# A change to a kernel

A Trainium2 kernel in raw Bass. Each change is traced through the code before it is run; then its result is given, and at the end why.

## The inputs

From the reference program:

~~~python
D_MODEL = 1024
BATCH = 1
SEQ = 256
DEPTH = 2
N_META = 16
BLOCK = 128
PAD = BLOCK - N_META
ROPE_THETA = 10000.0
NORM_EPS = 1e-6
MASK_VALUE = -1e30
MLA_HEADS = 8
MLA_Q_LORA = 256
MLA_KV_LORA = 128
MLA_NOPE = 64
MLA_ROPE = 32
MLA_V = 64
MLA_QK = MLA_NOPE + MLA_ROPE
SB_HEADS = 8
SB_HEAD_DIM = 64
DIFF_HEADS = 4
DIFF_HEAD_DIM = 64
DIFF_V_DIM = 2 * DIFF_HEAD_DIM
N_BRANCHES = 3
MLA_OUT = MLA_HEADS * MLA_V
SB_OUT = SB_HEADS * SB_HEAD_DIM
DIFF_QK = DIFF_HEADS * 2 * DIFF_HEAD_DIM
DIFF_OUT = DIFF_HEADS * DIFF_V_DIM
BRANCH_WIDTH = MLA_OUT + SB_OUT + DIFF_OUT
D_FF = 4 * D_MODEL
IN_SIZES = (MLA_Q_LORA, MLA_KV_LORA, MLA_ROPE,
            SB_OUT, SB_OUT, SB_OUT,
            DIFF_QK, DIFF_QK, DIFF_OUT,
            N_BRANCHES * D_MODEL)
IN_COLS = sum(IN_SIZES)
MOBA_HEAD_DIM = 128
MOBA_HEADS = D_MODEL // (2 * MOBA_HEAD_DIM)
MOBA_BLOCK = 256
MOBA_TOPK = 3
MOBA_QBLOCK = 32
GLA_DV = 128
GLA_HEADS = D_MODEL // (2 * GLA_DV)
GLA_DK = GLA_DV // 2
def setup_inputs(seed=0):
    out = dict(first_inputs(seed))
    for name, value in second_inputs(seed + 1).items():
        if name != "x":
            out[name + "_2"] = value
    return out
def setup_inputs(seed=0):
    import zlib
    import numpy as np
    out = dict(_drawn_inputs(seed))
    spreads = {}
    factors = {'mla_cq_norm_g': 8.0,
     'mla_ckv_norm_g': 6.136,
     'mla_q_norm_g': 8.0,
     'mla_k_norm_g': 7.693,
     'diff_q_norm_g': 3.447,
     'diff_k_norm_g': 3.57,
     'diff_out_norm_g': 3.11,
     'gate_b': 6.011,
     'rpe_bias_2': 10.772,
     'ev_gk_b_2': 8.0,
     'ev_norm_2': 27.923,
     'od_a_log_2': 3.989,
     'od_norm_2': 34.313}
    for name, (base, spread) in spreads.items():
        noise = np.random.default_rng([zlib.crc32(name.encode()), seed]).standard_normal(out[name].shape)
        drawn = base * np.exp(spread * noise) if base else spread * noise
        out[name] = __import__('jax').numpy.asarray(drawn.astype(out[name].dtype))
    for name, factor in factors.items():
        out[name] = (out[name] * factor).astype(out[name].dtype)
    return out
~~~

## The kernel

This version passes the check below. Parts that the changes do not touch are left out, as marked.

~~~python
import math
from contextlib import contextmanager
import numpy as np
import concourse.bass as bass
from concourse import mybir
F32 = mybir.dt.float32
ALU = mybir.AluOpType
ACT = mybir.ActivationFunctionType
AX = mybir.AxisListType.X
P = 128
D = 1024
DC = D // P
SEQ = 256
META = 16
T = META + SEQ
DEPTH = 2
EPS = 1e-6
LN_EPS = 1e-5
NEG = -1e30
TILES = [(0, META), (META, P), (META + P, P)]
Q2, Q1, Q0 = (0, T), (T, META + P), (T + META + P, META)
SW = T + META + P + META
SEGS = [(2, Q2), (1, Q1), (0, Q0)]
MLA_H, NOPE, ROPE, MV, MQK = 8, 64, 32, 64, 96
SB_H, SB_D = 8, 64
DF_H, DF_D = 4, 64
NE, TOPK, NG = 64, 6, 8
ROUTED_SCALE = 2.5
ALPHA = float((2 * DEPTH) ** 0.25)
CH = 64
WSLOT = 2048
BIG = 1e30
GROUP = 32
FOUR, HALVES, MOST = (0, 1, 2, 3), (0, 0, 1, 1), (0, 0, 0, 1)
BODY = (HALVES, FOUR, MOST, MOST, HALVES)
BODIES = 5
UNITS = 1 + len(BODY) * BODIES + 1
# ... lines 38 to 44 stand in the diff
    d = np.maximum(dist, 1).astype(np.float32)
    large = exact + (np.log(d / exact) / math.log(2048 / exact) * 16).astype(np.int32)
    return np.where(dist < exact, dist, np.minimum(large, 31))
def rope_table(d):
    inv = np.exp(-math.log(10000.0) * (2.0 * np.arange(d // 2, dtype=np.float32) / d)).astype(np.float32)
    out = np.zeros((2, P, 3, d // 2), np.float32)
    for t, (t0, n) in enumerate(TILES):
        ang = (np.arange(t0, t0 + n, dtype=np.float32)[:, None] * inv[None]).astype(np.float32)
        out[0, :n, t], out[1, :n, t] = np.cos(ang), np.sin(ang)
    return out
def unit_kind(u):
    return HALVES if u in (0, UNITS - 1) else BODY[(u - 1) % len(BODY)]
def groups():
    n_first, n_most, n_half = 4, 2 * BODIES, 4 * BODIES
    ranks = {"first": iter(range(n_first)), 3: iter(range(n_first, n_first + n_most)),
             2: iter(range(n_first + n_most, n_first + n_most + n_half)), 1: iter(range(n_first + n_most + n_half, NE))}
    out = []
    for u in range(UNITS):
        kind = unit_kind(u)
        rank = {}
        for g, x in enumerate(kind):
            if x not in rank:
                rank[x] = next(ranks["first" if u < 2 else kind.count(x)])
            out.append((u, x, rank[x], g - kind.index(x)))
    return out
def shape_constants():
    c = {}
    i = np.arange(P)
    c["ident"] = np.eye(P)
    c["ones"] = np.ones((P, P))
    am, sm = np.zeros((P, SW)), np.zeros((P, SW))
    rs = np.ones((P, SW))
    for t, (o, w) in SEGS:
        q = TILES[t][0] + i[:, None]
        k = np.arange(w)[None]
        am[:, o:o + w] = k <= q
        sm[:, o:o + w] = k < q
        rs[:, o + w - 1] = 0
    c["causal_add"] = np.where(am > 0, 0.0, NEG)
    c["strict_neg"] = -sm
    c["strict_add"] = np.where(sm > 0, 0.0, NEG)
    c["scan_keep"] = rs
    for n, d in (("mla", ROPE), ("df", DF_D)):
        tab = rope_table(d)
        c[n + "_cos"], c[n + "_sin"] = tab[0].reshape(P, -1), tab[1].reshape(P, -1)
    k = np.arange(2 * P)[None]
    c["mb_add"] = np.concatenate([np.where(k[:, :P] <= i[:, None], 0.0, NEG), np.where(k <= i[:, None] + P, 0.0, NEG)], 1)
    same = (i[:, None] // CH) == (i[None] // CH)
    c["cum"] = same & (i[:, None] <= i[None])
    c["chunk_ones"] = same
    lev = []
    for s in range(6):
        b = 1 << s
        lev.append((i[:, None] // (2 * b) == i[None] // (2 * b)) & (i[:, None] % (2 * b) < b) & (i[None] % (2 * b) >= b))
    by_chunk = lambda m: np.concatenate([m[:CH, :CH], m[CH:, CH:]])
    c["levelT"] = np.concatenate([by_chunk(m) for m in lev], 1)
    c["chunk_cum"], c["chunk_ident"] = by_chunk(c["cum"]), by_chunk(c["ident"])
    c["gla_causalT"] = (i[:, None] % CH) <= np.arange(CH)[None]
    gk = np.ones((P, SEQ))
# ... lines 104 to 125 left out
    at, out = 0, {}
# ... lines 127 to 147 left out
def dense_parts():
    def wide(name, index, c0, n, rows=D, step=256, r0=0):
        return [(name, index, r0, rows, c0 + s * step, step) for s in range(n)]
    parts = []
    for L in range(DEPTH):
# ... lines 153 to 164 left out
    shared = [wide(f"sh_w_{n}_2", L, 0, 1) if n != "down" else wide("sh_w_down_2", L, 0, 1, 256, D)
              for L in range(DEPTH) for n in ("gate", "up", "down")]
# ... lines 167 to 174 left out
UP_AT, DOWN_AT = len(DENSE) - 2 * DEPTH, len(DENSE) - DEPTH
def slot_of(w):
    k, n = w.shape[0] // P, w.shape[1]
    out = np.zeros((P, WSLOT), w.dtype)
    out[:, 0:k * n] = w.reshape(k, P, n).transpose(1, 0, 2).reshape(P, k * n)
    return out
class Done:
    def __init__(self, nc, name, known):
        self.sem, self.n, self.known = nc.alloc_semaphore(name), 0, known.get(name, {})
        self.at, self.turns, self.loop = {}, {}, None
# ... lines 185 to 191 left out
        self.at[what] = self.n
    def of(self, *what):
        return self.known.get(what, 1)
# ... lines 195 to 199 left out
    def turns_of(self, *what):
        return self.known.get(("turns",) + what, 1)
class Ring:
    def __init__(self, mem, depth, ready):
        self.mem, self.depth, self.ready = mem, depth, ready
    def slot(self, n, k, w):
        return self.mem[:, n % self.depth, 0:k * w].rearrange("p (k w) -> p k w", k=k)
    def landed(self, n):
        return self.ready[n % self.depth], 16 * (n // self.depth + 1)
# ... lines 209 to 217 left out
def build(nc, io, out_ap, known):
    te, ve, ac, po, sp = nc.tensor, nc.vector, nc.scalar, nc.gpsimd, nc.sync
# ... lines 220 to 233 left out
    ARENA_N = 19608
    AR = sb("AR", [P, ARENA_N], F32)
    WD, WM = sb("wdense", [P, 4, WSLOT], F32), sb("wmoe", [P, 6, WSLOT], F32)
# ... lines 237 to 239 left out
    dense = Ring(WD, 4, [nc.alloc_semaphore(f"dense_landed{s}") for s in range(4)])
    experts_landed = [[nc.alloc_semaphore(f"experts_landed{r}_{L}") for r in range(RING)] for L in range(DEPTH)]
# ... lines 242 to 245 left out
    EPOCHS = DEPTH + 1
    PES = [Done(nc, f"pe_done{e}", known) for e in range(EPOCHS)]
# ... lines 248 to 250 left out
    dense_at = known.get("dense_at", {})
# ... lines 252 to 259 left out
    def area(at, *dims):
        n = int(np.prod(dims))
        assert at + n <= ARENA_N, (at, n)
# ... lines 263 to 275 left out
    def ps(*what):
        return PS[:, bank_of.get(what, 0), :]
    ident, ones = cst("ident"), cst("ones")
    ONE = EPSC[:, 2:3]
    S = SEQ
# ... lines 281 to 283 left out
    CROW = WM[:, ADA + 2, 0:D]
# ... lines 285 to 298 left out
    GATES = [flat(wm_flat[:, 2 * WSLOT:2 * WSLOT + 12 * T], 12 * T, 12), area(A3, 12, T)]
# ... lines 300 to 318 left out
                       (gla, 1), (moba, 1), (gg, 1), (heads, 1), (gg, 1), (moba, 1), (gg, 1), (heads, 1), (moba, 1), (mv, 1),
                       (moba, 1), (mv, 1), (heads, 1), (mv, 1), (moba, 1), (heads, 1), (mv, 1), (moba, 2))
    def odd_order(ba, qkv, silu, qk, p0, p1, v0, v1, gate, gated, chunks, out):
        return in_turn((ba, 1), (qkv, 2), (ba, 1), (qkv, 1), (p0, 1), (p1, 1), (qkv, 1), (silu, 1), (p0, 1), (qkv, 1), (p0, 1),
                       (p1, 1), (silu, 1), (qkv, 1), (p1, 1), (qkv, 2), (silu, 1), (qkv, 1), (silu, 1), (qkv, 3),
                       (silu, 1), (qkv, 1), (silu, 1), (qkv, 3), (silu, 1), (qkv, 1), (silu, 1), (qk, 1), (qkv, 1), (qk, 1),
                       (qk, 1), (qk, 1), (qkv, 1), (qk, 1), (qk, 1), (qk, 1), (qkv, 1), (qk, 1), (qk, 1), (qk, 1),
                       (qkv, 1), (qk, 1), (qk, 1), (qkv, 1), (p0, 1), (p1, 1), (qkv, 1), (p0, 1), (p1, 1), (qkv, 1),
                       (p0, 1), (p1, 1), (silu, 1), (gate, 1), (silu, 1), (silu, 1),
                       (p0, 1), (p1, 1), (silu, 1), (gate, 1), (p0, 1), (p1, 1), (v0, 1),
                       (p0, 1), (p1, 1), (gate, 1), (p0, 1), (p1, 1), (v1, 1), (gate, 1),
                       (p0, 1), (p1, 1), (gate, 1), (p0, 1), (p1, 1), (gate, 1),
                       (p0, 1), (p1, 1), (gate, 1), (p0, 1), (p1, 1), (gate, 1),
                       (p0, 1), (p1, 1), (gated, 1), (p0, 1), (p1, 1), (gated, 1), (p0, 1), (chunks, 1), (p1, 1),
                       (chunks, 2), (out, 1), (chunks, 2), (out, 1), (chunks, 1), (out, 2), (chunks, 2), (out, 1), (chunks, 1), (out, 2),
                       (chunks, 2), (out, 1), (chunks, 1), (out, 5))
    F, RL = area(0, 32, T), area(32 * T, 8, T)
    SQF = area(0, DC, T)
    WA = [WORK[:, SW * j:SW * (j + 1)] for j in range(8)]
    PT0 = [WORK[:, 8 * SW + j * 656:8 * SW + j * 656 + T] for j in range(2)]
    PT1 = [WORK[:, 8 * SW + j * 656 + T:8 * SW + (j + 1) * 656] for j in range(2)]
    E_MIX, E_MQ, E_MK, E_MV = area(0, DC, S), area(2048, 4, S), area(3072, 4, S), area(4096, 2, 512)
    E_GQ, E_GK, E_GV, E_GG = area(5120, 2, S), area(5632, 2, S), area(6144, 2, 512), area(7168, 4, S)
    E_GL, E_RB, E_RPB, E_BIAS = area(8192, S), area(8448, 4, 512), area(10496, 4, P), area(11008, 4, 384)
    E_PB = [area(12544 + 384 * j, 384) for j in range(2)]
    E_PT = [area(8448 + 384 * j, 384) for j in range(4)]
    E_LG, E_BC, E_KE, E_QE, E_KN = [area(14080 + 512 * j, 2, S) for j in range(5)]
    E_DL, E_KNT, E_OG = area(16640, 2, 4), area(16648, 2, S), area(17160, 4, S)
    E_ATM, E_STA = area(18184, 4, 2, CH), area(18696, 2, P)
    skew = nc.dram_tensor("skew", (P, 4, 512), F32, kind="Internal").ap()
    O_MIX, O_GATE, O_KV, O_QC = area(0, DC, S), area(2048, 8, S), area(4096, 16, S), area(8192, 8, S)
    O_BA, O_BETA, O_GD, O_SP, O_EA = (area(10240, 2, 16), area(10272, 2, 8), area(10288, 2, 8), area(10304, 2, 8),
                                     area(10320, 8))
    O_STATE, O_SMALL = area(10328, 8, P), area(11352, 2, 32)
    O_KEEP = 11416
    O_RAW = [wm_flat[:, 10 * DC * P + j * (S + 3):10 * DC * P + (j + 1) * (S + 3)] for j in range(4)]
    O_TILES = [AR[:, O_KEEP + j * DC * P:O_KEEP + (j + 1) * DC * P] for j in range(8)]
    O_TILES += [wm_flat[:, j * DC * P:(j + 1) * DC * P] for j in range(10)]
    O_SQ = [area(4096 + 512 * j, 8, CH) for j in range(2)]
    CHUNKS = [(0, 0), (0, 1), (1, 0), (1, 1)]
    HALF = [slice(0, CH), slice(CH, P)]
    O_Q, O_K, O_V = area(8192, 4, 8, CH), area(4096, 4, 8, CH), area(6144, 4, 8, CH)
    O_FOURS = [x[:, :, 4 * q:4 * q + 4, :] for x in (O_Q, O_K, O_V) for q in range(2)]
    O_HALVES = [area(4 * S * j, 4, 4, CH) for j in range(2)]
    LN_SQ = area(0, DC, S)
    def odd_tiles(t):
        a = O_TILES[9 * t:9 * t + 9]
        long = [x.rearrange("p (h c) -> p h c", h=8) for x in a[0:6]]
        short = [x[:, 512 * j:512 * j + 512].rearrange("p (h c) -> p h c", h=8) for x in a[6:9] for j in range(2)]
        return long + short
    class At:
        def __init__(self):
            self.at = 0
        def get(self, *dims):
            self.at += int(np.prod(dims))
            return area(self.at - int(np.prod(dims)), *dims)
    ar = At()
    M_SC, M_SE, M_WT = ar.get(2, NE), ar.get(2, 72), ar.get(2, NE)
# ... lines 377 to 383 stand in the diff
    M_KEY, M_CMP, M_COL = ar.get(NE), ar.get(NE), ar.get(16)
    M_MORE, M_BELOW, M_RKO = ar.get(4 * (NU - UNITS)), ar.get(4 * (NU - UNITS)), ar.get(S)
    M_NT, M_EVEN, M_ABOVE = ar.get(2), ar.get(NU - UNITS), ar.get(4)
    M_IX = sb("IX", [P, 2], mybir.dt.uint32)
    M_NUM = ar.get(SEQ)
    M_PM1, M_WC1 = ar.get(2, 4, GROUP), ar.get(2, 4, 2)
    tokens = [nc.dram_tensor(f"tokens{L}", (SEQ, D), F32, kind="Internal").ap() for L in range(DEPTH)]
    tokens_stored = [nc.alloc_semaphore(f"tokens_stored{L}") for L in range(DEPTH)]
# ... lines 392 to 399 stand in the diff
    assert ar.at <= AHEAD - WSLOT, ar.at
    B_GU, B_X, B_D = 4, 5, (6, 7)
    def summed(c):
        return PS[:, c // 2, c % 2 * S:(c % 2 + 1) * S]
    def weights(L, e):
        return [io["experts"][L, e, which] for which in range(3)]
# ... lines 406 to 414 stand in the diff
        return [(2, u, x) for x in sorted(set(kind))]
    LOADS = gate_up_loads(0, unit_kind(0)) + [x for u in range(1, UNITS) for x in
                                              gate_up_loads(u, unit_kind(u)) + down_loads(u - 1, unit_kind(u - 1))]
    LOADS += down_loads(UNITS - 1, unit_kind(UNITS - 1))
    MORE_AT = len(LOADS) - 8
    def weights_at(L, e):
        return [io["experts"][L, bass.ds(e, 1), which].rearrange("o p w -> (o p) w") for which in range(3)]
    @contextmanager
    def repeat(engine, done, n, *what):
        before = done.n
        with engine.Fori(0, n) as i:
            done.loop = what, i
            yield i
            done.loop = None
        done.turns[what] = done.n - before
        if isinstance(n, int):
            done.n = before + n * done.turns[what]
    def tensor_program():
        PE, VE, AC = PES[0], VES[0], ACS[0]
        owed, turn, held = [[] for _ in range(8)], [0], []
        uses = [0]
        def reader(j):
            return (VE, AC)[j % 2]
        def mm(out, lhsT, rhs, start=True, stop=True):
            return te.matmul(out, lhsT, rhs, start=start, stop=stop, skip_group_check=True)
        def transposed(out, src):
            n = src.shape[0]
            return te.matmul(out, src, ident[0:n, 0:n], start=True, stop=True, is_transpose=True, skip_group_check=True)
        def bank(what, *readers):
            while turn[0] % 8 in held:
                turn[0] += 1
            b = turn[0] % 8
            turn[0] += 1
            for done, label in owed[b]:
                te.wait_ge(done.sem, done.of(*label))
            owed[b] = [(done, what) for done in readers]
            assert what not in bank_of, what
            bank_of[what] = b
            return PS[:, b, :]
        def take(k, w):
            n = uses[0]
            uses[0] += 1
            te.wait_ge(*dense.landed(n))
            return dense.slot(n, k, w)
        def used(n=None):
            dense_at[uses[0] - 1 if n is None else n] = (PES.index(PE), PE.n)
        def sum_k(out, lhs, rhs, more=True):
            for j, (a, b) in enumerate(zip(lhs, rhs)):
                m = mm(out, a, b, start=j == 0, stop=j == len(lhs) - 1)
            return m
        def column_sums(what, src, width):
            o = bank(what, AC)
            PE.up(sum_k(o[:, 0:width], [ones] * len(src), src), *what)
        def feature_steps(what, src, kc, width, n_slots, readers, fresh=None):
            for s in range(n_slots):
                n, slot = uses[0], take(kc, 256)
                for j in range(2):
                    label = what + (2 * s + j,)
                    o = bank(label, readers(2 * s + j))
# ... lines 474 to 481 left out
        def token_steps(what, src, kc, tiles, n_slots, readers, step=256, leave=()):
            for s in range(n_slots):
                use, slot = uses[0], take(kc, step)
                for t, (t0, n) in enumerate(tiles):
# ... lines 486 to 499 left out
                    if t == len(tiles) - 1:
                        used(use)
# ... lines 502 to 539 left out
        def first_layer(L):
            lo = META if L == DEPTH - 1 else 0
            o = bank(("x square sums", L), AC)
            for c in range(DC):
                if L == 0:
                    te.wait_ge(AC.sem, AC.of("x squared", c // 4))
                elif c % 2 == 0:
# ... lines 547 to 652 left out
            def branch_steps(br):
                for s in range(2):
                    slot, use = take(4, 512), uses[0] - 1
                    for j in range(4):
# ... lines 657 to 660 left out
                        if j == 3:
                            used(use)
# ... lines 663 to 719 left out
            with repeat(te, PE, 4, "ff1", L) as i:
                for s in range(4):
                    te.wait_ge(dense.ready[(n0 + s) % 4], 16 * ((n0 + s) // 4 + 1) + 16 * i)
                    slot = dense.slot(n0 + s, DC, 256)
# ... lines 724 to 732 left out
            for i in range(4):
                for s in range(4):
                    dense_at[n0 + 4 * i + s] = (0, PE.at[("ff1 used", L, s)] + i * PE.turns[("ff1", L)])
# ... lines 736 to 739 left out
            with repeat(te, PE, 2, "ff2", L) as i:
                for u in range(2):
                    te.wait_ge(VE.sem, VE.of("ff2 added", L, u) - per + per * i)
                    for s in range(4):
                        te.wait_ge(dense.ready[(n0 + s) % 4], 16 * ((n0 + s) // 4 + 1 + u) + 32 * i)
                        slot = dense.slot(n0 + s, DC, 256)
# ... lines 746 to 750 left out
            for i in range(2):
                for u in range(2):
                    for s in range(4):
                        dense_at[n0 + 8 * i + 4 * u + s] = (0, PE.at[("ff2 used", L, u, s)] + i * PE.turns[("ff2", L)])
# ... lines 755 to 1047 left out
        def moe_layer(L):
# ... lines 1049 to 1111 left out
            def first_x(half):
                o = bank(("first x", L, half), AC)
                for c in range(4):
                    for t in range(2):
                        m = mm(o[:, c * P:(c + 1) * P], M_HT[:, t, (4 * half + c) * P:(4 * half + c + 1) * P],
# ... lines 1117 to 1139 left out
            def gather(half, what):
                for c in range(4):
                    m = transposed(PS[:, B_X, c * P:(c + 1) * P], M_XT[:, (4 * half + c) * P:(4 * half + c + 1) * P])
# ... lines 1143 to 1147 left out
            def gate_up(kind, slots, what, fresh=False):
                for g in range(2):
                    w = [slots(g, x).rearrange("p (k w) -> p k w", k=DC) for x in sorted(set(kind))]
                    for k in range(DC):
                        if fresh and g == 0 and k % 4 == 0:
                            te.wait_ge(AC.sem, AC.of("first x", L, k // 4))
                        for at, n, x in spread(kind):
                            m = mm(PS[at:at + n, B_GU, g * 256:(g + 1) * 256], M_XG[:, k, at:at + n], w[x][:, k, :],
# ... lines 1156 to 1159 left out
            def down(kind, slots, what):
                w = [slots(2, x).rearrange("p (k w) -> p k w", k=2) for x in sorted(set(kind))]
                for q in range(2):
                    for f in range(2):
                        for at, n, x in spread(kind):
                            m = mm(PS[at:at + n, B_D[q], :], M_HB[:, f, at:at + n], w[x][:, f, 512 * q:512 * q + 512],
                                   start=f == 0, stop=f == 1)
                    PE.up(m, *what, q)
            def add_up(q, what, first=False):
                for c in range(4):
                    m = mm(summed(4 * q + c), M_YE[:, q, c * P:(c + 1) * P], M_PWT.rearrange("p t s -> p (t s)"), start=first and c % 2 == 0, stop=False)
                PE.up(m, *what, q)
            def turn_hidden(what):
                for f in range(2):
                    m = transposed(PS[:, B_D[0], f * P:(f + 1) * P], M_HM[:, f * P:(f + 1) * P])
                PE.up(m, *what)
            def slots(u, extra=0):
                def slot(which, x):
                    n = LOADS.index((which, u if which < 2 else u - 1, x))
                    te.wait_ge(experts_landed[L][n % RING], 16 * (n // RING + 1) + extra)
                    return ring_slot(n % RING, free)
# ... lines 1181 to 1192 left out
            def shared_down():
                te.wait_ge(shared_down_landed, 16 * (L + 1))
                for c in range(DC):
                    for k in range(2):
                        m = mm(summed(c), SHD[:, k, c * P:(c + 1) * P], M_EX[:, 1, k, :], start=False, stop=False)
                PE.up(m, "shared down", L)
            def unit(what, kind, last, slots, landings, at, u):
# ... lines 1200 to 1210 left out
                if last:
                    te.wait_ge(AC.sem, at(AC, what + ("turned before",)))
                    te.wait_ge(VE.sem, at(VE, what + ("numbers before",)))
                    down(last, slots, what + ("d",))
# ... lines 1215 to 1222 left out
                if last:
# ... lines 1224 to 1228 left out
                if last:
# ... lines 1230 to 1233 left out
                if last:
# ... lines 1235 to 1253 left out
            def last_slot(which, x):
                n = LOADS.index((which, UNITS - 1, x))
                te.wait_ge(experts_landed[L][n % RING], 16 * (n // RING + 1))
                return ring_slot(n % RING, free)
            return turns, lambda: down(HALVES, last_slot, ("last down", L))
        def moe_end(L, turns, last_down):
            te.wait_ge(VE.sem, VE.of("last weights", L))
# ... lines 1261 to 1265 left out
            def last_sums():
                for c in range(DC):
                    if c == 0:
                        te.wait_ge(VE.sem, VE.of("last ye", L))
                    if c == 4:
                        te.wait_ge(AC.sem, AC.of("last ye", L))
                    m = mm(summed(c), M_YE[:, c // 4, c % 4 * P:(c % 4 + 1) * P], M_PWT.rearrange("p t s -> p (t s)"), start=False, stop=c % 2 == 1)
# ... lines 1273 to 1277 left out
        for L in range(DEPTH):
# ... lines 1279 to 1282 left out
        PE, VE, AC = PES[1], VES[1], ACS[1]
# ... lines 1284 to 1286 left out
        PE, VE, AC = PES[2], VES[2], ACS[2]
        moe_end(1, turns, last_down)
    def vector_program():
        PE, VE, AC = PES[0], VES[0], ACS[0]
# ... lines 1291 to 1304 left out
        def even_tokens(what, n_slots, tiles, dst, quarter=None, leave=()):
            for s in range(n_slots):
                for t, (t0, n) in enumerate(tiles):
                    if t in leave:
                        pass
                    elif n == META:
# ... lines 1311 to 1314 left out
                    elif t % 2 == 0:
# ... lines 1316 to 1365 left out
        def ada_part(s, turn, at):
            ve.wait_ge(ada_landed[s], turn)
            for g in range(2):
                w = WM[:, s, D * g:D * g + D]
# ... lines 1370 to 1596 left out
        def layer_norm(what):
            ve.wait_ge(PE.sem, PE.of(what, "sums"))
            own()
            for c in range(DC):
                VE.up(ve.scalar_tensor_tensor(X2[:, c, :], ps(what, "sums")[:, 0:S], -1.0 / D, X2[:, c, :], ALU.mult, ALU.add),
# ... lines 1602 to 1744 left out
        def odd_mixer():
# ... lines 1746 to 1870 left out
            def chunks():
                decayed = odd_tiles(0)[1]
                for n, (t, u) in enumerate(CHUNKS):
# ... lines 1874 to 1884 left out
                    if n < 2:
                        t1, u1 = CHUNKS[n + 1]
                        last = odd_tiles(t1)[0].rearrange("q (h p) c -> q p h c", p=2)[:, :, :, CH * u1 + CH - 1:CH * u1 + CH]
                        own()
                        VE.up(ve.tensor_tensor(decayed.rearrange("q (p h) c -> q p h c", p=2), O_STATE.rearrange("q (p h) c -> q p h c", p=2),
                                               last.broadcast_to([P, 2, 4, P]), ALU.mult))
# ... lines 1891 to 1914 left out
        def moe_layer(L):
# ... lines 1916 to 2020 left out
            ex, hb = M_EX[:, 0], M_EX[:, 1]
# ... lines 2022 to 2057 left out
            def pair(what, p, before, at, u):
# ... lines 2059 to 2065 left out
                VE.up(ve.tensor_tensor(M_HM, M_HM, PS[:, B_GU, 0:256], ALU.mult))
                own()
                VE.up(ve.tensor_tensor(M_HM, M_HM, PS[:, B_GU, 256:512], ALU.mult), *what, "hidden")
# ... lines 2069 to 2072 left out
                if before:
                    for q in range(2):
                        ve.wait_ge(PE.sem, at(PE, what + ("d", q)))
                        VE.up(ve.tensor_copy(M_YE[:, q, :], PS[:, B_D[q], :]), *what, "ye", q)
# ... lines 2077 to 2091 left out
        def moe_end(L, last_weights):
            last_weights()
            VE.mark("last weights", L)
            ve.wait_ge(PE.sem, PE.of("last down", L, 0))
            VE.up(ve.tensor_copy(M_YE[:, 0, :], PS[:, B_D[0], :]), "last ye", L)
# ... lines 2097 to 2108 left out
        for L in range(DEPTH):
            first_layer(L)
        VE.mark("even h")
        for L, q in ((0, 4), (1, 1), (1, 4)):
# ... lines 2113 to 2117 left out
        PE, VE, AC = PES[1], VES[1], ACS[1]
# ... lines 2119 to 2121 left out
        PE, VE, AC = PES[2], VES[2], ACS[2]
        moe_end(1, last_weights)
    def scalar_program():
        PE, VE, AC = PES[0], VES[0], ACS[0]
        Copy, Exp, Ln, Square, Abs, Sigmoid = ACT.Copy, ACT.Exp, ACT.Ln, ACT.Square, ACT.Abs, ACT.Sigmoid
# ... lines 2127 to 2154 left out
        def norm_rope(what, TMt, d, work, L, between=iter(())):
# ... lines 2156 to 2177 left out
        def first_layer(L):
            lo = META if L == DEPTH - 1 else 0
            inverse_root(("x", L), ("x square sums", L), T, D)
# ... lines 2181 to 2294 left out
            inverse_root(("x2", L), ("x2 square sums", L), T - lo, D)
# ... lines 2296 to 2308 left out
        def layer_norm(what, dst, gain, shift, *label):
# ... lines 2310 to 2313 left out
            AC.up(act(ST[:, 0:S], ps(what, "square sums")[:, 0:S], Ln, EPSC[:, 1:2], 1.0 / D), what, "square sums")
# ... lines 2315 to 2334 left out
        def even_mixer():
# ... lines 2336 to 2363 left out
            def gla():
# ... lines 2365 to 2372 left out
                last = E_BC.rearrange("p a (n c) -> p a n c", c=CH)[:, :, :, CH - 1]
                AC.up(act(E_QE, E_BC, Exp))
                AC.up(act(E_KE, E_BC, Exp, scale=-1.0))
                for a in range(2):
                    for n in range(4):
                        AC.up(act(E_KN[:, a, n * CH:(n + 1) * CH], E_BC[:, a, n * CH:(n + 1) * CH], Exp, last[:, a, n:n + 1], -1.0))
                AC.up(act(E_DL, last, Exp), "gate exps")
# ... lines 2380 to 2405 left out
        def odd_mixer():
# ... lines 2407 to 2432 left out
            def silu():
                for j, z in enumerate(fours):
                    if j in (2, 3):
                        ac.wait_ge(VE.sem, VE.of("silu", j - 2))
                    elif j > 3:
# ... lines 2438 to 2471 left out
                yield
                yield
                yield
                yield
                for s in range(1, 6):
                    copy(("ax", t, s), XX, eight(ps("ax", t, s)))
                    yield
                    yield
                copy(("kct", t, 1), KCT[:, 4:8, :], heads(ps("kct", t, 1)))
                yield
            def gated():
                for t in range(2):
                    ac.wait_ge(PE.sem, PE.of("v turned", t, 1))
                own()
                for q in range(2):
                    AC.up(act(O_KV[:, 8 + 4 * q:12 + 4 * q, :], O_GATE[:, 4 * q:4 * q + 4, :], Sigmoid), "odd gate", "sigmoid", q)
                ac.preload_act_table_set("natural_log_exp_and_others")
                yield
                yield
            def chunks():
                for n, (t, r) in enumerate(CHUNKS):
                    yield
                    copy(("vn", t, r), odd_tiles(r)[5][:, 0:4, :], heads(ps("vn", t, r)))
                    yield
                    yield
            def out():
                for n, (t, r) in enumerate(CHUNKS):
                    sq = O_SQ[n % 2]
                    if n > 1:
                        ac.wait_ge(VE.sem, VE.of("odd", "normed", n - 2))
                    for p in range(2):
                        ac.wait_ge(PE.sem, PE.of("odd o", t, r, p))
                        AC.up(act(sq.rearrange("q (h p) c -> q p h c", p=2)[:, p], heads(ps("odd o", t, r, p)[:, 0:4 * CH]), Square), "odd", "squared", n)
                    yield
                    ac.wait_ge(PE.sem, PE.of("odd", "sums", n))
                    AC.up(act(sq, eight(ps("odd", "sums", n)), Ln, EPSC[:, 0:1], 1.0 / P), "odd", "sums", n)
                    own()
                    AC.up(act(sq, sq, Exp, scale=-0.5), "odd", "scale", n)
                    yield
                    yield
            nothing = iter(())
            run(odd_order(decay_inputs(), raw(), silu(), qk_norms(), prepare(0), prepare(1), nothing, nothing,
                          all_steps(("odd gate",), 8, lambda c, o: (O_GATE[:, c, :], o[:, 0:S])), gated(), chunks(), out()))
            layer_norm("odd ln", *modulated(2, "moe h", 1))
        def moe_layer(L):
            ac.wait_ge(PE.sem, PE.of("router", L))
            for t in range(2):
                AC.up(act(M_SC[:, t, :], ps("router", L, t)[:, 0:NE], Sigmoid), "router", L, t)
            AC.mark("router", L)
            for t in range(2):
                for q in range(2):
                    copy(("ht", L, t, q), M_HT[:, t, 512 * q:512 * q + 512], ps("ht", L, t, q))
            copy(("turned", L), M_TURN[0:NE, 0:S], ps("turned", L)[0:NE, 0:S])
            def x_half(half, label, bank):
                AC.up(act(M_XG[:, 4 * half:4 * half + 4, :], bank.rearrange("p (c s) -> p c s", c=4), Copy), *label)
            ac.wait_ge(PE.sem, PE.of("first x", L, 0))
            x_half(0, ("first x", L, 0), ps("first x", L, 0))
            copy(("weights turned", L), M_TURN[0:NE, S:2 * S], ps("weights turned", L)[0:NE, 0:S])
            copy(("group weights", L), M_WTG[:, :, 0:4 * UNITS], ps("group weights", L)[:, 0:8 * UNITS].rearrange("p (t g) -> p t g", t=2))
# ... lines 2531 to 2536 stand in the diff
                AC.at[what + ("turned before",)] = AC.n
                ac.wait_ge(PE.sem, at(PE, what + ("gu", 1)))
                AC.up(act(M_HM, PS[:, B_GU, 0:256], Sigmoid), *what, "sigmoid")
                for half in range(2):
                    ac.wait_ge(PE.sem, at(PE, what + (f"x{half}",)))
                    x_half(half, what + (f"x{half}",), PS[:, B_X, :])
                ac.wait_ge(PE.sem, at(PE, what + ("hb",)))
                AC.up(act(M_HB, PS[:, B_D[0], 0:2 * P].rearrange("p (f s) -> p f s", f=2), Copy), *what, "hb")
            static = lambda done, label: done.of(*label)
            for u in range(UNITS - 1):
                pair(("unit", L, u), static)
            AC.mark("before more", L)
            ac.wait_ge(VE.sem, VE.of("turns", L))
            turns = ac.value_load(NTI[0:1, L:L + 1], min_val=1, max_val=1 + NOV // 2)
            with repeat(ac, AC, turns, "more", L) as i:
                pair(("more", L), lambda done, label: done.of(*label) + done.turns_of("more", L) * i)
            ac.wait_ge(PE.sem, PE.of("before more", L) + PE.turns_of("more", L) * turns)
            ac.wait_ge(VE.sem, VE.of("before more", L) + VE.turns_of("more", L) * turns)
        def moe_end(L):
            ac.wait_ge(PE.sem, PE.of("last down", L, 1))
            AC.up(act(M_YE[:, 1, :], PS[:, B_D[1], :], Copy), "last ye", L)
            ac.preload_act_table_set("natural_log_exp_and_others")
            if L < DEPTH - 1:
                layer_norm(("ffn ln", L), *modulated(1, "odd h"))
            else:
                own_affine = [lambda c, part=part: col(f"ln_ffn_{part}_2", 8 * L + c) for part in "gb"]
                layer_norm(("ffn ln", L), X2, *own_affine, "finished")
        ac.dma_start(CST[:, 0:2 * P], io["const"][:, 0:2 * P]).then_inc(ones_load, 16)
        ac.dma_start(COLS[:], io["cols"]).then_inc(cols_load, 16)
        ac.preload_act_table_set("natural_log_exp_and_others")
        ac.wait_ge(VE.sem, VE.of("eps"))
        for j in range(2):
            ac.wait_ge(x_loads[j], 16)
            AC.up(act(SQX[:, 4 * j:4 * j + 4, :], X[:, 4 * j:4 * j + 4, :], Square), "x squared", j)
        ac.wait_ge(cols_load, 16)
        for L in range(DEPTH):
            first_layer(L)
        ac.wait_ge(later_loads, 64)
        even_mixer()
        moe_layer(0)
        PE, VE, AC = PES[1], VES[1], ACS[1]
        moe_end(0)
        odd_mixer()
        moe_layer(1)
        PE, VE, AC = PES[2], VES[2], ACS[2]
        moe_end(1)
    def gpsimd_program():
        PE, VE, AC = PES[0], VES[0], ACS[0]
        for L in range(DEPTH):
            if L:
                po.wait_ge(VE.sem, VE.of("ff2 ends", L - 1))
            po.wait_ge(PE.sem, PE.of("x square sums", L))
            POS.up(po.memset(QTM, 0.0))
            POS.up(po.memset(KTM, 0.0), "mla zeroed", L)
            po.wait_ge(PE.sem, PE.of("mla", L, MLA_H - 1, "out"))
            po.wait_ge(VE.sem, VE.of("attended a", L))
            POS.up(po.memset(DQ, 0.0))
            POS.up(po.memset(DK, 0.0), "diff zeroed", L)
# ... lines 2595 to 2602 left out
        def moe_layer(L):
            PE, VE, AC = PES[L], VES[L], ACS[L]
# ... lines 2605 to 2608 left out
            POS.up(po.memset(M_XT, 0.0), "tokens zeroed", L)
            for t in range(2):
                po.wait_ge(AC.sem, AC.of("ht", L, t, 1))
                po.dma_start(tokens[L][t * P:(t + 1) * P], M_HT[:, t, :]).then_inc(tokens_stored[L], 16)
            po.wait_ge(POS.sem, POS.of("tokens zeroed", L))
            po.wait_ge(tokens_stored[L], 32)
            def fetch(column):
                po.indirect_dma_start(M_XT, None, tokens[L],
# ... lines 2617 to 2631 left out
        for L in range(DEPTH):
            moe_layer(L)
    def sync_program():
        loads = [0]
        def load(count):
            for n in range(loads[0], loads[0] + count):
                if n >= dense.depth:
                    epoch, use = dense_at.get(n - dense.depth, (0, 1))
                    sp.wait_ge(PES[epoch].sem, use)
                rows, columns = DENSE[n][3], DENSE[n][5]
                size = rows // P * columns
                sp.dma_start(WD[:, n % dense.depth, 0:size], io["dense"][n, :, 0:size]).then_inc(dense.ready[n % dense.depth], 16)
            loads[0] += count
        def ada_load(L, i, first):
            for s in range(ADA):
                sp.dma_start(WM[:, s], io["ada"][L, 3 * (first + i) + s]).then_inc(ada_landed[s], 16)
        def tables():
            for j in range(2):
                sp.dma_start(X[:, 4 * j:4 * j + 4, :], io["xT"][:, 4 * j:4 * j + 4, :]).then_inc(x_loads[j], 16)
            load(2)
            sp.dma_start(CST[:, 2 * P:CONST_N], io["const"][:, 2 * P:]).then_inc(table_loads, 16)
            sp.dma_start(ROWS[:], io["rows"].partition_broadcast(P)).then_inc(table_loads, 16)
            load(2)
            sp.dma_start(RTR[:], io["router"]).then_inc(later_loads, 16)
            sp.dma_start(GKW[:], io["ev_gk_w2_2"][0]).then_inc(later_loads, 16)
            sp.dma_start(RPE[:], io["rpe_bias_2"]).then_inc(later_loads, 16)
        def first_layer(L):
            VE = VES[0]
            if L == 0:
                tables()
            load(38 if L else 34)
            for i in range(4):
                load(4)
                if i == 0:
                    sp.wait_ge(VE.sem, VE.of("h2", L))
                    if L == DEPTH - 1:
                        sp.dma_start(CST[:, LATE:LATE + LATE_N], io["late"]).then_inc(later_loads, 16)
                else:
                    sp.wait_ge(VE.sem, VE.of("ff1 ada", L) + VE.turns_of("ff1", L) * (i - 1))
                ada_load(L, i, 0)
            for i in range(4):
                load(4)
                if i == 0:
                    sp.wait_ge(VE.sem, VE.of("ff1 ends", L))
                else:
                    sp.wait_ge(VE.sem, VE.of("ff2 ada", L, (i - 1) % 2) + VE.turns_of("ff2", L) * ((i - 1) // 2))
                ada_load(L, i, 4)
        def even_mixer():
            load(13)
        def odd_mixer():
            load(19)
        def moe_layer(L, count, mixer_ends):
            PE, VE = PES[L], VES[L]
            at = loads[0] + count - 4
            up, down = io["dense"][UP_AT + L], io["dense"][DOWN_AT + L]
            def fill(n, src):
                sp.dma_start(ring_slot(n % RING, at), src).then_inc(experts_landed[L][n % RING], 16)
            def entry(at):
                return sp.value_load(EIDI[0:1, bass.ds(at, 1)], min_val=0, max_val=NE - 1)
            def used(which, x, label):
                return PE.of(*label, *(("gu", which) if which < 2 else ("d", 1)))
            n = 0
            for which, u, x in gate_up_loads(0, HALVES) + gate_up_loads(1, HALVES)[0:2]:
                fill(n, weights(L, 2 * u + x)[which])
                n += 1
            load(count)
            mixer_ends()
            while n < len(LOADS):
                which, u, x = LOADS[n]
                if n == 10:
                    sp.dma_start(SHD.rearrange("p k w -> p (k w)"), down).then_inc(shared_down_landed, 16)
                    sp.wait_ge(PE.sem, PE.of("router", L))
                    sp.dma_start(SHU, up).then_inc(shared_up_landed, 16)
                    sp.wait_ge(VE.sem, VE.of("by group", L))
                if n == MORE_AT:
                    break
                src = weights(L, 2 * u + x)[which] if u < 2 else weights_at(L, entry(4 * u + unit_kind(u).index(x)))[which]
# ... lines 2709 to 2716 stand in the diff
            n = MORE_AT
            per = PE.turns_of("more", L)
            sp.wait_ge(VE.sem, VE.of("entries", L))
            turns = sp.value_load(NTI[0:1, L:L + 1], min_val=1, max_val=1 + NOV // 2)
            before = [used(w0, x0, ("unit", L, u0 + (w0 == 2))) for w0, u0, x0 in LOADS[MORE_AT - RING:MORE_AT]]
            with sp.Fori(0, turns) as i:
                for j, (which, u, x) in enumerate(gate_up_loads(UNITS - 1, HALVES) + down_loads(UNITS - 2, HALVES)):
                    src = weights_at(L, entry(i * 4 + (4 * u + 2 * x)))[which]
                    sp.wait_ge(PE.sem, before[j] + per * i + (i >= 1) * max(0, used(which, x, ("more", L)) - per - before[j]))
                    fill(n + j, src)
            for x in range(2):
                src = weights_at(L, entry(turns * 4 + (4 * (UNITS - 2) + 2 * x)))[2]
                sp.wait_ge(PE.sem, before[6 + x])
                fill(n + 6 + x, src)
            sp.wait_ge(PE.sem, PE.of("more", L, "d", 1) - per + per * turns)
        for L in range(DEPTH):
            first_layer(L)
        even_mixer()
        sp.wait_ge(VES[0].sem, VES[0].of("modulations"))
        moe_layer(0, 5, lambda: sp.wait_ge(VES[0].sem, VES[0].of("even mix")))
        load(2)
        sp.wait_ge(PES[1].sem, PES[1].of("last down", 0, 1))
        odd_mixer()
        sp.wait_ge(PES[1].sem, PES[1].of("odd o", 1, 1, 1))
        moe_layer(1, 1, lambda: None)
        for c in range(0, DC, 2):
            sp.wait_ge(ACS[2].sem, ACS[2].of("finished", c + 1))
            sp.dma_start(out_ap[:, c:c + 2, :], X2[:, c:c + 2, :]).then_inc(stored, 16)
        sp.wait_ge(stored, 16 * DC // 2)
    tensor_program()
    vector_program()
    scalar_program()
    gpsimd_program()
    sync_program()
    counts = {done.sem.name: {**done.at, **{("turns",) + what: n for what, n in done.turns.items()}}
              for done in PES + VES + ACS + [POS]}
    counts["dense_at"] = dense_at
    return counts
def columns(a):
    return np.ascontiguousarray(a).reshape(-1, P).T
def kernel(**inputs):
    import concourse.bacc as bacc
    from concourse.bass_utils import run_bass_kernel_spmd
    get = {k: np.asarray(v) for k, v in inputs.items()}
    arrays = {}
    c = shape_constants()
    arrays["const"] = np.concatenate([c[n] for n, _ in CONST_W], 1)
    arrays["late"] = np.concatenate([c[n] for n, _ in LATE_W], 1)
    arrays["cols"] = np.ascontiguousarray(np.concatenate([columns(get[n]) for n, _ in COL_W], 1))
    arrays["rows"] = np.concatenate([get[n].reshape(-1) for n, _ in ROW_W])
    tokens = np.concatenate([get["meta_tokens"], get["x"][0]], 0)
    arrays["xT"] = np.ascontiguousarray(tokens.T.reshape(DC, P, T).transpose(1, 0, 2))
    arrays["dense"] = np.stack([slot_of(get[name][i][r0:r0 + rows, c0:c0 + n]) for name, i, r0, rows, c0, n in DENSE])
    arrays["ada"] = np.ascontiguousarray(get["ada_w_2"].transpose(0, 2, 1).reshape(DEPTH, 24, 2, P, D).transpose(0, 1, 3, 2, 4)
                                         .reshape(DEPTH, 24, P, WSLOT))
    arrays["experts"] = np.stack([[[slot_of(get[f"moe_w_{n}_2"][L, e]) for n in ("gate", "up", "down")] for e in range(NE)]
                                  for L in range(DEPTH)])
    arrays["router"] = np.ascontiguousarray(get["moe_router_w_2"].reshape(DEPTH, DC, P, NE).transpose(2, 0, 1, 3))
    for n in ("rpe_bias_2", "ev_gk_w2_2"):
        arrays[n] = np.ascontiguousarray(get[n])
    def program(known):
        nc = bacc.Bacc("TRN2", target_bir_lowering=False, num_devices=1)
        io = {n: nc.dram_tensor("in_" + n, a.shape, mybir.dt.from_np(a.dtype), kind="ExternalInput").ap()
              for n, a in arrays.items()}
        out = nc.dram_tensor("out_xT", (P, DC, SEQ), F32, kind="ExternalOutput").ap()
        return nc, build(nc, io, out, known)
    _, known = program({})
    nc, _ = program(known)
    r = run_bass_kernel_spmd(nc, [{"in_" + n: a for n, a in arrays.items()}], core_ids=[0])
    y = r.results[0]["out_xT"]
    return np.ascontiguousarray(y.transpose(2, 1, 0).reshape(1, SEQ, D))
~~~

## The check

Each version is built for the chip and then run in the instruction-level simulator with its race detector on. The run must end, and the outputs must be finite and agree with the reference within bounds. A version can fail by a data race, a semaphore race, a deadlock, NaN or inf, wrong values, a read of memory that it has not written, or a refusal by the build. The simulator fills memory that was never written with NaN and refuses most reads of bytes that still belong to an earlier tile.

## Change 1, to the kernel above

~~~diff
--- before.py
+++ after.py
@@ -38,7 +38,7 @@
 MORE_TABLES, SHARED_UP, SHARED_DOWN = 2, 3, 4
 NOV = SEQ * TOPK // (GROUP + 1)
 NU = UNITS + NOV // 2 + 2
-RING = 12
+RING = 13
 OUTSIDE = 512
 def rpe_bucket(dist):
     exact = 16
@@ -377,7 +377,8 @@
     M_G8, M_GS, M_GM = ar.get(2, 8, 8), ar.get(2, 12), ar.get(2, 8)
     M_M8, M_RP, M_Y = ar.get(2, 8), ar.get(2, 72), ar.get(2, D)
     M_SEL, M_WC = ar.get(2, NE), ar.get(2, 4, 2)
-    M_HT, M_EX, M_XG, M_XT = ar.get(2, D), ar.get(2, 2, S), ar.get(DC, P), ar.get(D)
+    M_HT, M_XG, M_XT = ar.get(2, D), ar.get(DC, P), ar.get(D)
+    M_EX, M_YE = M_HT[:, 0].rearrange("p (h f s) -> p h f s", h=2, f=2), M_HT[:, 1].rearrange("p (q w) -> p q w", q=2)
     M_PM, M_PWT, M_IW = ar.get(2, 4, GROUP), ar.get(2, P), ar.get(NU, 2)
     M_RKG, M_WTG = ar.get(2, 4 * NU), ar.get(2, 4 * NU)
     M_TURN, M_RKT, M_ONE = ar.get(2 * S), ar.get(S), ar.get(4 * UNITS)
@@ -392,8 +393,8 @@
     numbered = [nc.alloc_semaphore(f"numbered{L}") for L in range(DEPTH)]
     first_numbered = [nc.alloc_semaphore(f"first_numbered{L}") for L in range(DEPTH)]
     tokens_landed = [nc.alloc_semaphore(f"tokens_landed{L}") for L in range(DEPTH)]
-    M_HB, M_YE, M_HM = ar.get(2, P), ar.get(2, 512), ar.get(256)
-    AHEAD = ARENA_N - 2 * WSLOT
+    M_HB, M_HM = ar.get(2, P), ar.get(256)
+    AHEAD = ARENA_N - 3 * WSLOT
     SHD = area(AHEAD - WSLOT, 2, D)
     SHU = M_Y.rearrange("p t d -> p (t d)")
     shared_up_landed, shared_down_landed = nc.alloc_semaphore("shared_up_landed"), nc.alloc_semaphore("shared_down_landed")
@@ -406,9 +407,9 @@
     def ring_slot(r, at):
         if r < 6:
             return WM[:, r]
-        if r < 8:
+        if r < 9:
             return AR[:, AHEAD + (r - 6) * WSLOT:AHEAD + (r - 5) * WSLOT]
-        return WD[:, (at + r - 8) % dense.depth]
+        return WD[:, (at + r - 9) % dense.depth]
     def gate_up_loads(u, kind):
         return [(which, u, x) for which in range(2) for x in sorted(set(kind))]
     def down_loads(u, kind):
@@ -2531,6 +2532,7 @@
             ac.wait_ge(PE.sem, PE.of("first x", L, 1))
             x_half(1, ("first x", L, 1), ps("first x", L, 1))
             ac.wait_ge(PE.sem, PE.of("shared gate", L))
+            ac.wait_ge(tokens_stored[L], 32)
             AC.up(act(M_EX[:, 0], ps("shared gate", L).rearrange("p (f s) -> p f s", f=2), Sigmoid), "shared sigmoid", L)
             def pair(what, at):
                 AC.at[what + ("x1 read before",)] = AC.n - (0 if what == ("unit", L, 0) else 1)
@@ -2709,8 +2711,8 @@
                 if n >= RING:
                     w0, u0, x0 = LOADS[n - RING]
                     sp.wait_ge(PE.sem, used(w0, x0, ("unit", L, u0 + (w0 == 2))))
-                elif n >= 8:
-                    epoch, use = dense_at.get(at + n - 8, (0, 1))
+                elif n >= 9:
+                    epoch, use = dense_at.get(at + n - 9, (0, 1))
                     sp.wait_ge(PES[epoch].sem, use)
                 fill(n, src)
                 n += 1
~~~

### Trace

1. The hunks in order.
 - `RING = 13` (was 12): ring indices `n % RING`, landing counts `n // RING`, and the slices of `LOADS` by `RING`.
 - `M_EX`, `M_YE` become views of `M_HT[:, 0]` and `M_HT[:, 1]`.
 - `M_YE` leaves `ar`; `AHEAD = ARENA_N - 3 * WSLOT`; `SHD` follows `AHEAD`.
 - `ring_slot`: 0–5 in `WM`, 6–8 in `AR`, 9–12 in `WD[:, (at + r - 9) % 4]`.
 - Scalar engine: new `ac.wait_ge(tokens_stored[L], 32)` before the shared sigmoid.
 - Sync queue: first fills wait on `dense_at` from n = 9 with `at + n - 9`.

2. Space. `ar` loses 2·2·256 = 1024 (`M_EX`) and 2·512 = 1024 (`M_YE`) floats, 2048 together. The limit in `assert ar.at <= AHEAD - WSLOT` goes from 19608 − 6144 = 13464 to 19608 − 8192 = 11416, also 2048 less. The margin is the same, so the assert that held before still holds.

3. Arena slots. New slots 6, 7, 8 start at 13464, 15512, 17560; the last ends at 19608. `SHD` is 11416..13464. Nothing overlaps inside this layout.

4. Does slot 6 land on live even-mixer data at 13464..15512 (`E_LG`, `E_BC`, part of `E_KE`)? Fill n = 6 follows `mixer_ends()`, which waits for `"even mix"`. The lines that mark it are left out, but the neighbouring slots already relied on it for `E_KN` and `E_OG`. For layer 1, `sp.wait_ge(PES[1].sem, PES[1].of("odd o", 1, 1, 1))` stands before `moe_layer(1, ...)`, and `odd o` of the last chunk ends the chunk chain. No printed access contradicts either.

5. Views. `M_HT[:, 0]` is 1024 wide and splits as h=2, f=2, s=256; `M_HT[:, 1]` splits as q=2, w=512. Both shapes are the old ones, so later slices stay legal.

6. Do `M_EX` writes hit `M_HT` while it is read? Printed readers are `first_x` on TensorE and the two token stores. The scalar engine has passed `PE.of("first x", L, 1)` and now waits for 32 on `tokens_stored[L]`. Each store adds 16, so 32 means both are complete, which is the full count the Trainium skill demands of a DMA semaphore. `M_EX[:, 0]` is therefore written after both.

7. `M_YE` is first written by VectorE after `PE.of ... ("d", 0)` of unit 1. That `down` uses `M_HB`, which needs the scalar engine's `"sigmoid"` of unit 0, issued after the new wait. So the overwrite of `M_HT[:, 1]` also comes after the stores. Can the new wait hang? The stores need `AC.of("ht", L, t, 1)`, raised earlier on the same scalar program, and nothing printed in the stores needs the shared sigmoid. It closes as far as printed.

8. Ring arithmetic. `UNITS` = 27. One body has 2+4+2+2+2 = 12 experts; five bodies give 60, plus 2+2 = 64 experts, so `len(LOADS)` = 192 and `MORE_AT` = 184. Now 184 % 13 = 2. The dynamic loop has 4 + 2 = 6 fills, in slots 2..7. The two final fills are n = 190 and 191, in slots 8 and 9. Before the change 184 % 12 = 4: the loop used 4..9 and the final fills used 10 and 11.

9. Landing counts. Slot 9 gets n = 9, 22, ..., 191: 191 // 13 + 1 = 15 fills, and `last_slot` waits for 16·15 = 240. Slot 8 likewise gets 15. The loop touches neither, so no extra is owed. `before[j]` is taken from `LOADS[MORE_AT - RING + j]`, the former tenant of the same slot; `before[7]` is load 178. The reuse inside the ring is right.

10. First fills. n = 9 uses `dense_at.get(at + 0)` and writes `WD[at % 4]`; n = 12 uses `at + 3`. The index and slot shift together.

11. Who writes `WD` after the ring? For layer 0 the sync queue runs `moe_layer(0, 5, ...)`, then `load(2)`, and only then `sp.wait_ge(PES[1].sem, PES[1].of("last down", 0, 1))`. Which slots does `load(2)` take? Loads so far: layer 0 has 4 + 34 + 32 = 70, layer 1 has 38 + 32 = 70, even mixer 13, total 153. Hence `at` = 153 + 5 − 4 = 154, and after `load(5)` `loads[0]` is 158. `load(2)` is n = 158, 159, going to `WD` slots 2 and 3.

12. Ring slot 9 is `WD[(154 + 9 - 9) % 4]` = `WD[2]`. This holds load 191, the down weights of the last unit's expert x = 1. Under the old layout slots 10 and 11 were `WD[(154 + 2) % 4]` = 0 and `WD[1]`, clear of 158 and 159. So the new ring moved a final fill under the prefetch.

13. Does a wait protect it? `load` waits for `dense_at.get(n - 4)`, here use 154, a dense use from before the ring took over the slot. The line before it, `sp.wait_ge(PE.sem, PE.of("more", L, "d", 1) - per + per * turns)`, covers the loop's last `down`, which reads unit UNITS−2 (slots 6, 7). The reader of slot 9 is `down(HALVES, last_slot, ("last down", L))`, run as `last_down` in `moe_end`, later than that increment. The wait on `"last down"` is issued after `load(2)`.

14. So `sp.dma_start(WD[:, 2, ...])` for n = 158 has nothing ordering it against TensorE's read of `w[1]` in the last `down`, nor against the DMA of fill 191 itself, whose landing the sync queue never awaits. The Trainium skill's DMA page says two DMAs on one queue are not ordered without the completion semaphore. Both are conflicts over the same bytes.

15. Slot 10 = `WD[3]` under load 159 last held n = 179, a gate load of unit 25, read before the loop's last `down`. That one is safe. Layer 1 has no such `load(2)` after its ring.

16. Weighing. The aliasing of `M_HT` is closed by the added wait and the spaces balance. The unordered overwrite of `WD[2]` follows from fixed indices on every schedule. Wrong values could result too, but the race detector would meet the unordered accesses first. The forecast is a data race around the last unit of layer 0.

Verdict before the run: it fails with a data race (chance of passing: 4 in 100).

### Result

The version failed with a data race.

~~~text
RaceCondition: Single-core race (core 0)
WRITE(wdense) without proper synchronization with prior op WRITE(wdense) that updates experts_landed9_0 to 240, but this WRITE only waited on experts_landed9_0 >= 224. Both are SDMA packets (numbered per (queue, engine) ring, over the whole run, in the order their producers registered them): prior is packets on HWDGE queue of SP (qSPDynamicHW) engines 0,1,2,3,4,5,6,7,8,9,10,11,12,13,14,15 (#407 on engine 0); current is packets on HWDGE queue of SP (qSPDynamicHW) engines 0,1,2,3,4,5,6,7,8,9,10,11,12,13,14,15 (#408 on engine 0): same ring (engine 0), but no packet from #407 up to (not including) [cut]
Prior Instruction I-21486 :  SP DMACopy out=[dt.float32@wdense_set+4096:[[8192, 128], [1, 2048]], R64[SP_bcreg0_lo:SP_bcreg0_hi]] in=[dt.float32@in_experts_set:R[SP_tmp_21484][[2048, 128], [1, 2048]], R64[SP_bcreg0_lo:SP_bcreg0_hi]] queue=qSPDynamicHW mode=Copy oob_is_err=True cce_op=AluOpType.bypass single_packet=False ant_dge_precooked=True  update:S[experts_landed9_0]+=16
Current Instruction I-21493 :  SP DMACopy wait:S[pe_done0]>=571 out=[dt.float32@wdense_set+4096:[[8192, 128], [1, 128]]] in=[dt.float32@in_dense_set+41418752:[[2048, 128], [1, 128]]] queue=qSPDynamicHW mode=Copy oob_is_err=True cce_op=AluOpType.bypass single_packet=False ant_dge_precooked=True  update:S[dense_landed2]+=16
~~~

## Trying a fix

Steps 11 to 14 found it. Prior I-21486 is fill 191, raising `experts_landed9_0` to 240 at wdense+4096, which is `WD[2]`; current I-21493 is load 158 of `load(2)`, waiting only for `pe_done0` >= 571. The existing "last down" wait must precede `load(2)`, covering landing and read.

~~~diff
--- before.py
+++ after.py
@@ -2737,6 +2737,6 @@
         sp.wait_ge(VES[0].sem, VES[0].of("modulations"))
         moe_layer(0, 5, lambda: sp.wait_ge(VES[0].sem, VES[0].of("even mix")))
+        sp.wait_ge(PES[1].sem, PES[1].of("last down", 0, 1))
         load(2)
-        sp.wait_ge(PES[1].sem, PES[1].of("last down", 0, 1))
         odd_mixer()
         sp.wait_ge(PES[1].sem, PES[1].of("odd o", 1, 1, 1))
~~~

TensorE's last down waits for 240 on slot 9 before reading it, so its completion orders both the landing and the read before loads 158 and 159. Neither load feeds that down, so no wait cycle appears, and load counts and slots stay the same. The remaining risk is layer 1, which the first run may not have reached: slot 6, `SHD` and `M_XT` lie over different odd-mixer bytes there, partly behind left-out waits. Chance of passing: 83 in 100.

The patched version passed the check.

The pass confirms that `of("last down", 0, 1)` orders both the landing and the read. The patch cures the fault (the patched version was not run on a chip). The `pe_done0` >= 571 that the first try quotes is the wait on that instruction itself; the queue had also passed the `"more"` wait, which covers neither fill 191 nor its reader. The patch gives up the overlap of loads 158 and 159 with the last `down`. The forecast's layer 1 doubt touched left-out waits. No printed place needs the same mend.

## Why change 1 failed

The Trainium skill's DMA page decides it: a later DMA on the same queue is not ordered after an earlier DMA's write until the full count of the earlier one's completion semaphore has been waited for.

Before the change, `WD[2]` and `WD[3]` were ring slots 8 and 9, which held the loop's last two fills. The `"more"` wait released them, so `load(2)` was safe.

On a chip the weights could mix, and TensorE's last `down` could read overwritten columns (not run).

The trace in hindsight. Steps 11 to 14 decided it, and their numbers hold when recounted. The pair that the check named is the write after write of step 14. That step words the DMA rule too broadly: within one ring a later packet's write does come after an earlier packet's read, and what is unordered there is an access after an earlier write, as here. The TensorE read named beside it is equally unordered in the code, but the message does not name it.

Steps 4 and 7 rest partly on left-out lines: what marks `"even mix"`, and the pair bodies. The patched version keeps the aliasing, the added `tokens_stored` wait and the arena layout, so its pass settles those doubts as far as the simulator checks. It says nothing about the chip.

To carry over. When a ring's depth changes, recompute which physical slot its last fills occupy, and check that the next user of that slot waits for the reader of those fills and not for an earlier loop's reader.
